# A change to a kernel

A Trainium2 kernel in raw Bass. Each change is traced through the code before it is run; then its result is given, and at the end why.

## The inputs

From the reference program:

~~~python
D_MODEL = 2048
BATCH = 1
SEQ = 256
DEPTH = 1
CHUNK = 64
HEAD_DIM = 128
N_HEADS_SB = 8
N_HEADS_CA = 8
W_SB = N_HEADS_SB * HEAD_DIM
W_CA = N_HEADS_CA * HEAD_DIM
LEFT_CHUNKS = 8
BAND = (LEFT_CHUNKS + 1) * CHUNK
REL_CLIP = 128
N_REL = REL_CLIP + CHUNK
Q_BLOCK = 128
D_FF = -(-8 * D_MODEL // (3 * 256)) * 256
D_PLE = 256
EPS = 1e-6
NEG = -1e30
IN_COLS = 3 * W_SB + 3 * W_CA + 2 * D_MODEL
DEPTH_2 = 2
N_MEM = 256
SC_WIDTH = 1024
SC_KERNEL = 3
SSD_HEADS = 32
SSD_HEAD_DIM = 64
SSD_WIDTH = SSD_HEADS * SSD_HEAD_DIM
SSD_STATE = 128
SSD_GROUPS = 4
SSD_CONV = 4
SSD_CHUNK = 128
SSD_CONV_DIM = SSD_WIDTH + 2 * SSD_GROUPS * SSD_STATE
DT_MIN = 0.001
DT_MAX = 0.1
MLA_HEADS = 16
MLA_Q_RANK = 768
MLA_KV_RANK = 512
MLA_NOPE = 128
MLA_ROPE = 64
MLA_V = 128
MLA_WIDTH = MLA_HEADS * MLA_V
ROPE_THETA = 10000.0
MEM_HEADS = 4
MEM_HEAD_DIM = 128
MEM_WIDTH = MEM_HEADS * MEM_HEAD_DIM
EVEN_IN = sum(EVEN_SPLITS)
EVEN_OUT = SC_WIDTH + SSD_WIDTH + MEM_WIDTH
def setup_inputs(seed=0):
    out = dict(first_inputs(seed))
    for name, value in second_inputs(seed + 1).items():
        if name != "x":
            out[name + "_2"] = value
    return out
def setup_inputs(seed=0):
    import zlib
    import numpy as np
    out = dict(_drawn_inputs(seed))
    spreads = {}
    factors = {'g_ple': 5.52,
     'mem_norm_w_2': 8.0,
     'ssd_conv_b_2': 6.653,
     'mem_k0_2': 3.869,
     'mem_v0_2': 3.078,
     'norm1_w_2': 6.241,
     'mla_q_norm_w_2': 8.0,
     'mla_kv_norm_w_2': 8.0,
     'mem_k1_2': 3.312}
    for name, (base, spread) in spreads.items():
        noise = np.random.default_rng([zlib.crc32(name.encode()), seed]).standard_normal(out[name].shape)
        drawn = base * np.exp(spread * noise) if base else spread * noise
        out[name] = __import__('jax').numpy.asarray(drawn.astype(out[name].dtype))
    for name, factor in factors.items():
        out[name] = (out[name] * factor).astype(out[name].dtype)
    return out
~~~

## The kernel

This version passes the check below. Parts that the changes do not touch are left out, as marked.

~~~python
from contextlib import ExitStack
import numpy as np
import concourse.bass as bass
from concourse import mybir
F32 = mybir.dt.float32
F32R = mybir.dt.float32r
I32 = mybir.dt.int32
ALU = mybir.AluOpType
ACT = mybir.ActivationFunctionType
AX = mybir.AxisListType
P = 128
TOK = 256
TH = TOK // P
D = 2048
NBW = 512
# ... lines 16 to 22 left out
HALF = 64
# ... lines 24 to 30 left out
L_SCALE = 192 ** -0.5
# ... lines 32 to 60 left out
def rows_of(ap, h):
    return ap.rearrange("p (b h n) -> p b h n", h=2, n=HALF)[:, :, h, :]
# ... lines 63 to 82 left out
def program(nc, io, ctx):
# ... lines 84 to 87 left out
    def sem(name):
        return ctx.enter_context(nc.semaphore(name))
# ... lines 90 to 96 left out
    END = WD + 88 * K
# ... lines 98 to 111 left out
    ident = place("ident", [P, P], F32, END + 20 * K)
# ... lines 113 to 121 left out
    qk_b = [place(f"qk_b{s}", [P, TOK // SQ, 2 * SQ], F32, at) for s, at in enumerate(HEAD_AT)]
    v_h = [place(f"v_h{s}", [P, TH, HD], F32, at + 2 * K) for s, at in enumerate(HEAD_AT)]
# ... lines 124 to 126 left out
    H3 = 3 * P
    kinds = ("sb", "ca")
    z = {k: place(f"z_{k}", [P, H3], F32, T0 + 10 * K + 1536 * n) for n, k in enumerate(kinds)}
    prob = {k: place(f"prob_{k}", [P, H3], F32, T0 + 13 * K + 1536 * n) for n, k in enumerate(kinds)}
    keep = place("keep", [P, H3], F32, T0 + 16 * K)
    drop = place("drop", [P, H3], F32, T0 + 18 * K)
    left = place("left", [P, H3], F32, T0 + 20 * K)
    p_t = [place(f"p_t{s}", [P, H3], F32, T0 + 22 * K + 1536 * s) for s in range(2)]
    sm = place("sm", [P, 8], F32, T0 + 29 * K)
    e_rows = place("e_rows", [8, H3], F32, T0 + 30 * K)
    bias = place("bias", [P, 8, H3], F32, T0 + 32 * K)
# ... lines 138 to 180 left out
    for n, at in enumerate((AT, WD + 60 * K)):
# ... lines 182 to 185 left out
    set_b = [[place(f"set{n}_b{x}", [P, TOK // SQ, P], F32, at[x]) for x in range(2)] for n, at in enumerate(SETS)]
    set_t = [[place(f"set{n}_t{x}", [P, 4, TOK], F32, at[2 + x]) for x in range(2)] for n, at in enumerate(SETS)]
# ... lines 188 to 193 left out
    (kr, cosn, sinn, ang, ang2, ang3, lz0, lz1, lp0, lp1, lpt0, lpt1) = row_of(
        WD + 73 * K, ("kr", [P, TH, 64], F32), ("cosn", [P, TH, 64], F32), ("sinn", [P, TH, 64], F32),
        ("ang", [P, TH, 64], F32), ("ang2", [P, TH, 64], F32), ("ang3", [P, TH, 64], F32),
        ("lz0", [P, H3], F32), ("lz1", [P, H3], F32), ("lp0", [P, H3], F32), ("lp1", [P, H3], F32),
        ("lpt0", [P, H3], F32), ("lpt1", [P, H3], F32))
    lz, lp, lpt = (lz0, lz1), (lp0, lp1), (lpt0, lpt1)
    kr_pad = place("kr_pad", [P, TH, 192], F32, WD + 76 * K)
    kr_t = place("kr_t", [P, 2, TOK], F32, END + 16 * K)
    lqk, q_b, lrope0 = row_of(
        XT + 3 * K, ("lqk", [P, 2, 2, TOK], F32), ("q_b", [P, TOK // SQ, 2 * SQ], F32), ("lrope0", [P, TH, P], F32))
    k_b = place("k_b", [P, TOK // SQ, 2 * SQ], F32, WD + 86 * K)
    lv = [place(f"lv{n}", [P, TH, HD], F32, XT + at * K) for n, at in enumerate((14, 10, 11))]
# ... lines 206 to 209 left out
    lr = (lr0, lr1)
    causal = place("causal", [P, H3], F32, END + 21 * K)
# ... lines 212 to 216 left out
    acc = [ctx.enter_context(nc.psum_tensor(f"acc{n}", [P, NBW], F32)) for n in range(4)]
    turn = [ctx.enter_context(nc.psum_tensor(f"turn{n}", [P, NBW], F32)) for n in range(2)]
    ps_s = ctx.enter_context(nc.psum_tensor("ps_s", [P, NBW], F32))
    ps_y = ctx.enter_context(nc.psum_tensor("ps_y", [P, NBW], F32))
# ... lines 221 to 301 left out
    l_rot, l_qr_ps, l_qk, l_qr, l_scores, l_z, l_max, l_exp, l_inv, l_pt_ps, l_pt, l_y_ps, l_y = (
# ... lines 303 to 320 left out
        n, at = divmod(b * units + k - RES_AT[stage][step], units)
# ... lines 322 to 328 left out
    def _(sp):
# ... lines 330 to 333 left out
        def load_mem_c(n):
            w = slice(2 * MEM_C[n][0], 2 * MEM_C[n][1])
# ... lines 336 to 355 left out
    def _(pool):
# ... lines 357 to 369 left out
        pool.memset(ident[:, :], 0.0).then_inc(zeroed, 1)
# ... lines 371 to 373 left out
        pool.affine_select(out=ident[:, :], in_=ident[:, :], compare_op=ALU.not_equal, fill=1.0, base=0,
# ... lines 375 to 387 left out
        for at in (0, TOK):
# ... lines 389 to 414 left out
        pool.dma_start(d_e[:, 0:H3], e_rows[:, :]).then_inc(bias_in, 16)
        pool.wait_ge(bias_in, 16)
        pool.dma_start(bass.AP(d_skew.tensor, 0, [[8 * 4 * P + 1, P], [4 * P, 8], [1, H3]]),
                       bass.AP(d_e.tensor, 0, [[0, P], [4 * P, 8], [1, H3]])).then_inc(bias_in, 16)
        pool.wait_ge(bias_in, 32)
        pool.dma_start(bias[:, :, 0:P], d_skew[:, :, TOK - 1:H3 - 1]).then_inc(bias_in, 16)
        pool.dma_start(bias[:, :, P:H3], d_skew[:, :, P - 1:H3 - 1]).then_inc(bias_in, 16)
        pool.wait_ge(bias_in, 64)
        pool.memset(bias[0:CHUNK, :, CHUNK:P], NEG).then_inc(bias_ready, 1)
        pool.memset(bias[0:CHUNK, :, H3 - CHUNK:H3], NEG).then_inc(bias_ready, 1)
# ... lines 425 to 598 left out
        for at in (0, TOK):
# ... lines 600 to 658 left out
                    pool.wait_ge(tile_moved[s], 16 * (STORED["ukv"] + 1 + 1))
                load_k(0)
                load_v(0)
                load_rope(1)
        all_stored(STORED["oout"])
        pool.wait_ge(m_yt_ps, 8)
        load_v(1)
        for j in range(1, 8):
            pool.wait_ge(l_qk, j)
            if j + 1 < 8:
                load_rope(j + 1)
            load_q(j)
            load_k(j)
            for J in (2 * j, 2 * j + 1):
                load_v(J)
        pool.wait_ge(l_tile, 4)
        pool.dma_start(fin[:, :], io["final_norm"].partition_broadcast(P)).then_inc(late_in, 16)
        pool.wait_ge(turn_lo, 2 * (TURN["oy"] + 3) + 2)
        for b in range(4):
            free = [] if b < 2 else [(sums_out, B0["oout"] + b + 1)]
            load_tile(halves(d_x4), At(b), b % 2, free)
        for t in range(TH):
            pool.wait_ge(mean_ready, 8 + t)
            pool.tensor_tensor(rstd[:, 14 + t:15 + t], mean[:, 14 + t:15 + t], expo[:, 0:1], ALU.pow)\
                .then_inc(rstd_ready, 1)
    @block.tensor
    def _(pe):
        def unit(u, src, chunk, bank, first, last, width=NBW):
            s = u.slot
            pe.wait_ge(hi_ready, u.times(1, 1))
            for c in range(UCH):
                w = slice(c * width, (c + 1) * width)
                for t in range(TH):
                    out = acc[2 * bank + t][:, 0:width]
                    for x in range(2):
                        nc.tensor.matmul(out, src[x][:, chunk + c, t * P:(t + 1) * P], w_hi[:, s, w],
                                         start=first and c == 0 and x == 0, stop=False)
            pe.wait_ge(lo_ready, u.times(1, 1 + RING))
            for c in range(UCH):
                w = slice(c * width, (c + 1) * width)
                for t in range(TH):
                    mm = nc.tensor.matmul(acc[2 * bank + t][:, 0:width], src[0][:, chunk + c, t * P:(t + 1) * P],
                                          w_lo[:, s, w], start=False, stop=last and c == UCH - 1)
            mm.then_inc(unit_used, 1)
        def last_units(u, src, chunk, bank):
            for t in range(TH):
                out = acc[2 * bank + t][:, :]
                for n in range(SPLIT_T):
                    if t == 0:
                        pe.wait_ge(lo_ready, u + n + 1 + RING)
                    for c in range(UCH):
                        w = slice(c * NBW, (c + 1) * NBW)
                        s = (u + n) % RING
                        k = (chunk + UCH * n) % 20 + c
                        a_hi = src[0][:, k, t * P:(t + 1) * P]
                        a_lo = src[1][:, k, t * P:(t + 1) * P]
                        nc.tensor.matmul(out, a_hi, w_hi[:, s, w], start=False, stop=False)
                        nc.tensor.matmul(out, a_hi, w_lo[:, s, w], start=False, stop=False)
# ... lines 717 to 727 stand in the diff
            pe.wait_ge(ready, value)
            for h in range(2):
                pe.wait_ge(turn_lo, n.times(2, h + 1))
                for c in range(2):
                    for t in range(TH):
                        at = (2 * h + c) * P
                        mm = nc.tensor.transpose(turn[h][:, (c * TH + t) * P:(c * TH + t + 1) * P],
                                                 src[:, t, at:at + P], ident[:, :])
                mm.then_inc(turned, 1)
        def source(turns, k):
            if k % 2 == 0:
                pe.wait_ge(turn_lo, 2 * (turns + k // 2) + 4)
        pe.sem_inc(unit_used, RING)
        pe.sem_inc(at_scores, 2)
        pe.sem_inc(at_y_ps, 2)
        pe.sem_inc(l_y_ps, 2)
        pe.sem_inc(turned, 16)
        pe.wait_ge(ones_ready, 1)
        for _ in range(AHEAD):
            nc.tensor.matmul(ps_s[:, 0:TOK], ones[:, 0:P], ones[:, :], start=True, stop=True)
        for b in range(4):
            pe.wait_ge(sums_out, B0["mem"] + b + 1)
            for k in range(8):
                pe.wait_ge(turn_lo, 2 * TURN["mem"] + 2 + k + 1)
                unit(At(U0["mem"] + 8 * b + k), mem_t, UCH * k, b % 2, k == 0, k == 7)
        pe.wait_ge(const_ready, 1)
        with pe.Fori(0, 6) as i:
            for b in range(2):
                pe.wait_ge(sums_out, blk("win", b, i).times(1, 1))
                for k in range(8):
                    source(TURN["x"], k)
                    unit(At(U0["win"] + 8 * b + k, i, 16), x_t, UCH * k, b, k == 0, k == 7)
        def attend(p, i):
            for j in range(4):
                J, m, s, kind = At(j, i, 4), At(j // 2, i, 2), j % 2, ("sb", "ca")[j % 2]
                if p == HEAD_AT_UNIT[j] + 1:
                    pe.wait_ge(at_qk, J.times(1, 2))
                    pe.wait_ge(at_z, J.times(1, 1))
                    q, k = qk_t[s][:, 0:TOK], qk_t[s][:, TOK:2 * TOK]
                    nc.tensor.matmul(ps_s[:, 0:P], q[:, 0:P], k[:, 0:P], start=True, stop=True)
                    nc.tensor.matmul(ps_s[:, P:H3], q[:, P:TOK], k, start=True, stop=True)\
                        .then_inc(at_scores, 1)
                if p == HEAD_AT_UNIT[j] + 5:
                    pe.wait_ge(at_prob[kind], m.times(1, 1))
                    pe.wait_ge(at_pt, J.times(1, 1))
                    turn_rows([prob[kind][:, c * P:(c + 1) * P] for c in range(3)]).then_inc(at_pt_ps, 1)
                if p == HEAD_AT_UNIT[j] + 6:
                    pe.wait_ge(at_pt, J.times(1, 2))
                    pe.wait_ge(at_y_lo, J.times(1, 1))
                    pe.wait_ge(at_loaded[j], At(0, i, 1).times(80, 80))
                    nc.tensor.matmul(ps_y[:, 0:TOK], v_h[j][:, 0, :], p_t[s][:, 0:TOK],
                                     start=True, stop=False)
                    nc.tensor.matmul(ps_y[:, P:TOK], v_h[j][:, 1, :], p_t[s][:, TOK:H3],
                                     start=False, stop=True).then_inc(at_y_ps, 1)
        for i in range(4):
            for b in range(2):
                pe.wait_ge(sums_out, blk("win", 12 + b, i).times(1, 1))
                for k in range(8):
# ... lines 786 to 794 left out
        for c in range(2):
            for t in range(TH):
                mm = nc.tensor.transpose(ps_s[:, (2 * c + t) * P:(2 * c + t + 1) * P],
                                         pl_row[:, t, c * P:(c + 1) * P], ident[:, :])
        mm.then_inc(pe_once, 1)
# ... lines 800 to 810 left out
        before = residual("mix", m_t, 8, TURN["mix"], TURN["ffn"], (sums_out, B0["mix"] + 3 + 3),
                          lambda: turn_tile(At(TURN["mix"] + 3), tile[0], tile_ready, 6))
# ... lines 813 to 820 left out
        def opening_pair(stage, src, turns, width=NBW):
            for q, (b, k) in enumerate(FIRST):
# ... lines 823 to 829 left out
        before = residual("ffo", ff_t, 22, TURN["ffo"], TURN["ple"], (sums_out, B0["ffo"] + 3 + 3), None)
# ... lines 831 to 834 left out
        before = residual("gate", x_t, 8, TURN["ple"], TURN["x3"], (tile_ready, 4 + 3 + 3), before)
        def mem_job(n, J, p):
            _, _, pr_, pt_, y_, th_, sm_ = mbuf[n]
            qkv_ = mqkv[n][J.k % len(mqkv[n])]
            if p == 1:
# ... lines 840 to 843 left out
                for t in range(TH):
                    mm = nc.tensor.matmul(ps_s[:, t * TOK:(t + 1) * TOK], set_t[n][0][:, j % 4, t * P:(t + 1) * P],
                                          set_t[n][1][:, j % 4, :], start=True, stop=True)
                mm.then_inc(m_scores, 1)
            if p == 4:
                pe.wait_ge(m_exp, J.times(1, 1))
                for k in range(2):
                    for t in range(TH):
                        mm = nc.tensor.transpose(turn[1][:, (2 * k + t) * P:(2 * k + t + 1) * P],
                                                 pr_[:, t * TOK + k * P:t * TOK + (k + 1) * P], ident[:, :])
                mm.then_inc(m_pt_ps, 1)
            if p == 5:
# ... lines 856 to 861 left out
                for t in range(TH):
                    for k in range(2):
                        mm = nc.tensor.matmul(ps_y[:, t * P:(t + 1) * P], pt_[:, (2 * k + t) * P:(2 * k + t + 1) * P],
                                              qkv_[:, 2, k, :], start=k == 0, stop=k == 1)
                mm.then_inc(m_y_ps, 1)
            if p == 7:
                pe.wait_ge(m_y, J.times(1, 1))
                for t in range(TH):
                    mm = nc.tensor.transpose(ps_y[:, TOK + t * P:TOK + (t + 1) * P], y_[:, t, :], ident[:, :])
                mm.then_inc(m_yt_ps, 1)
        def pair_of(stage, b0, i, per, units, src, chunk, beside=None, turns=None, before=None):
# ... lines 873 to 890 left out
        for c in range(16):
            w = slice(64 * c, 64 * c + 64)
            for x in range(2):
                mm = nc.tensor.matmul(ps_y[0:64, 0:TOK], w_hi[:, u.slot, w], x3_t[x][:, c, :],
                                      start=c == 0 and x == 0, stop=c == 15 and x == 1)
        mm.then_inc(unit_used, 1)
        def time_steps(p):
            if p == 1:
                pe.wait_ge(dt_v, 1)
                for t in range(TH):
                    for part in range(2):
                        mm = nc.tensor.matmul(ps_y[:, TOK + 32 * t:TOK + 32 * t + 32], dt_t[:, t * P:(t + 1) * P],
                                              ident[0:64, 32 * part:32 * part + 32], start=part == 0, stop=part == 1)
                mm.then_inc(pe_once, 1)
            if p == 5:
                pe.wait_ge(dt_v, 4)
                pe.wait_ge(mask_ready, 2)
                nc.tensor.matmul(ps_y[:, 64:128], tri[:, :], d_a[:, :], start=True, stop=True)
                nc.tensor.matmul(ps_y[:, 128:192], ones[:, 0:P], d_a[:, :], start=True, stop=True)\
                    .then_inc(pe_once, 1)
            if p == 7:
                pe.wait_ge(dt_v, 5)
                nc.tensor.transpose(ps_s[0:64, 0:P], acum[:, :], ident[:, :]).then_inc(pe_once, 1)
        pair_of("ez", 0, 0, 0, 8, x3_t, 0, time_steps)
        def ssd(p, g):
            n = At(g)
            if p == 7:
# ... lines 918 to 920 left out
                turn_rows([cv[:, c, t * P:(t + 1) * P] for t in range(TH) for c in range(4)]).then_inc(s_xt, 1)
                nc.tensor.transpose(ps_s[:, 0:P], cv[:, 4, 0:P], ident[:, :])
                for t in range(TH):
                    w = slice(t * P, (t + 1) * P)
                    mm = nc.tensor.matmul(ps_s[:, (1 + t) * P:(2 + t) * P], cv[:, 4, w], cv[:, 5, w],
                                          start=True, stop=True)
                mm.then_inc(s_cb, 1)
            if p == 10:
                pe.wait_ge(s_xde, n.times(1, 1))
                nc.tensor.matmul(ps_s[:, :], bm_t[:, :], xde[:, :], start=True, stop=True).then_inc(s_st, 1)
            if p == 12:
# ... lines 932 to 934 left out
                for t in range(TH):
                    for h in range(HG):
                        w = slice(h * SP_, (h + 1) * SP_)
                        for half in range(2):
                            r = slice(half * SP_, (half + 1) * SP_)
                            nc.tensor.matmul(turn[t][r, w], dec[:, t, h * P + half * SP_:h * P + (half + 1) * SP_],
                                             xdt[:, t, w], start=True, stop=True, tile_position=(0, half * SP_))
                pe.wait_ge(turn_lo, 2 * (TURN["sy"] + g) + 2)
                nc.tensor.matmul(ps_y[:, :], cv[:, 5, P:TOK], st[:, :], start=True, stop=True).then_inc(s_y, 1)
        def turn_group(p, n):
            for h in range(2):
                if p == (4 if n < 3 else 1) + 3 * h:
                    pe.wait_ge(s_tile, n + 1)
                    pe.wait_ge(turn_lo, 2 * (TURN["sy"] + n) + h + 2)
                    for c in range(2):
                        for t in range(TH):
                            at = (2 * h + c) * P
                            mm = nc.tensor.transpose(ps_y[:, (c * TH + t) * P:(c * TH + t + 1) * P],
                                                     yb[:, t, at:at + P], ident[:, :])
                    mm.then_inc(turned, 1)
# ... lines 955 to 960 left out
        for q, (b, k) in enumerate(EOUT_ORDER):
# ... lines 962 to 969 left out
            unit(At(U0["eout"] + q), z_t, UCH * k, (B0["eout"] + b) % 2, k == 0, k == 13)
        for b in range(2, 4):
            pe.wait_ge(sums_out, B0["eout"] + b + 1)
            for k in range(14):
                unit(At(U0["eout"] + 14 * b + k), z_t, UCH * k, (B0["eout"] + b) % 2, k == 0, k == 13)
        opening_pair("olow", x_t, TURN["x4"], OLW)
        pe.wait_ge(sums_out, B0["olow"] + 3)
        for k in range(8):
            unit(At(U0["olow"] + 16 + k), x_t, UCH * k, 0, k == 0, k == 7, OLW)
        def latents(h):
            if h == 0:
                pe.wait_ge(sums_out, B0["olow"] + 2 + 3)
            pe.wait_ge(lat_lo, h + 1)
            for c in range(2):
                for t in range(TH):
                    at = (2 * h + c) * P
                    mm = nc.tensor.transpose(turn[h % 2][:, (c * TH + t) * P:(c * TH + t + 1) * P],
                                             lat[:, t, at:at + P], ident[:, :])
            mm.then_inc(lat_ps, 1)
        def omem_beside(p):
            if p in (2, 4, 6, 8, 10):
                latents(p // 2 - 1)
            if p == 14:
                pe.wait_ge(r_kr, 1)
                for a in range(2):
                    at = 64 * (1 - a)
                    for t in range(TH):
                        mm = nc.tensor.transpose(ps_s[:, (a * TH + t) * P:(a * TH + t + 1) * P],
                                                 kr_pad[:, t, at:at + P], ident[:, :])
                mm.then_inc(pe_once, 1)
        pair_of("omem", 0, 0, 0, 8, x_t, 0, omem_beside)
        pe.wait_ge(lat_lo, 7)
        pe.wait_ge(act_once, 12)
        for b in range(6):
            n = B0["uq"] + b
            pe.wait_ge(sums_out, n + 1)
            for k in range(3):
                p = 3 * b + k
                for j in range(4):
                    mem_job(1, At(4 + j), p - 7 * j - 6)
                unit(At(U0["uq"] + p), lat_t, UCH * k, n % 2, k == 0, k == 2)
        for b in range(8):
            n = B0["ukv"] + b
            pe.wait_ge(sums_out, n + 1)
            for k in range(2):
                p = 2 * b + k
                for j in range(4):
                    mem_job(1, At(4 + j), 18 + p - 7 * j - 6)
                unit(At(U0["ukv"] + p), lat_t, 6 + UCH * k, n % 2, k == 0, k == 1)
        def latent_heads(p):
            if p == 0:
                mem_job(1, At(7), 7)
            for J in range(16):
                s, q = J % 2, p - 2 * J
                if q == 0 and J % 2 == 0:
                    pe.wait_ge(l_rot, J // 2 + 1)
                    pe.wait_ge(l_pt, J + 1)
                    for t in range(TH):
# ... lines 1028 to 1047 stand in the diff
                    pe.wait_ge(at_loaded[1 + J % 2], AT_LOADS + 16 * (J // 2 + 1))
                    v = lv[J % 3]
                    nc.tensor.matmul(ps_y[:, 0:P], lpt[s][:, 0:P], v[:, 0, :], start=True, stop=True)
                    nc.tensor.matmul(ps_y[:, P:TOK], lpt[s][:, P:TOK], v[:, 0, :],
                                     start=True, stop=False)
                    nc.tensor.matmul(ps_y[:, P:TOK], lpt[s][:, TOK:H3], v[:, 1, :],
                                     start=False, stop=True).then_inc(l_y_ps, 1)
            for n in range(3, 4):
                for h in range(2):
                    if p == GATED + 8 * n + 2 * h:
                        pe.wait_ge(l_tile, n + 1)
                        pe.wait_ge(turn_lo, 2 * (TURN["oy"] + n) + h + 2)
                        for c in range(2):
                            for t in range(TH):
                                at = n * NBW + (2 * h + c) * P
                                mm = nc.tensor.transpose(turn[0][:, (c * TH + t) * P:(c * TH + t + 1) * P],
                                                         ybuf[:, t, at:at + P], ident[:, :])
                        mm.then_inc(turned, 1)
        for b in range(4):
            n = B0["zc"] + b
            pe.wait_ge(sums_out, n + 1)
            for k in range(8):
                latent_heads(8 * b + k)
                unit(At(U0["zc"] + 8 * b + k), x_t, UCH * k, n % 2, k == 0, k == 7)
        pe.wait_ge(m_lo, 9)
        for b in range(4):
            n = B0["oout"] + b
            pe.wait_ge(sums_out, n + 1)
            for k in range(10 if b < 3 else 10 - SPLIT_T):
                if b == 0:
                    latent_heads(32 + k)
                    if k >= 2:
                        pe.wait_ge(turn_lo, 2 * TURN["oy"] + k - 1 + 2)
                unit(At(U0["oout"] + 10 * b + k), o_t, (16 + UCH * k) % 20, n % 2, k == 0, k == 9)
        last_units(U0["oout"] + 40 - SPLIT_T, o_t, 16 + UCH * (10 - SPLIT_T), (B0["oout"] + 3) % 2)
    @block.scalar
    def _(act):
        def split(u):
            act.wait_ge(raw_landed[u.slot], u.landed())
            act.wait_ge(unit_used, u.times(1, 1))
            nc.scalar.activation(w_hi[:, u.slot, :], raw[:, u.slot, :], ACT.Copy).then_inc(hi_ready, 1)
        def splits(stage, units, first, i, per, hook=None):
            for k in range(units):
                if hook:
                    hook(k)
                split(At(U0[stage] + first + k + LEAD, i, per))
        def summed(u):
            act.wait_ge(unit_used, u.times(1, 1 + RING))
        def high(n, dst, b, g=None):
            for h in range(2):
                act.wait_ge(turned, n.times(2, h + 1))
                if g is None:
                    at = dst[0][:, bass.ds(b.times(4, 2 * h), 2), :].rearrange("p c t -> p (c t)")
                    last = nc.scalar.activation(at, turn[h][:, :], ACT.Copy)
                else:
                    for c in range(2):
                        at = dst[0][:, bass.ds(b.times(4, 2 * h + c), 1), :].rearrange("p c t -> p (c t)")
                        last = nc.scalar.activation(at, turn[h][:, c * TOK:(c + 1) * TOK], ACT.Copy,
                                                    scale=gain[:, bass.ds(b.times(4, 2 * h + c + g), 1)])
                last.then_inc(turn_hi, 1)
        def high_blocks(n, src, dst, b, g=None):
# ... lines 1109 to 1137 left out
        def mem_high(k):
            for n, (first, _) in enumerate(MEM_C):
# ... lines 1140 to 1189 left out
        def attend(p, i):
            for j in range(4):
# ... lines 1192 to 1194 left out
                if p == HEAD_AT_UNIT[j] + 2 and kind == "ca":
                    act.wait_ge(at_max, m.times(1, 1))
                    for x, w in enumerate((slice(0, P), slice(P, H3))):
# ... lines 1198 to 1203 left out
                if p == HEAD_AT_UNIT[j] + 6:
                    act.wait_ge(at_y_ps, J.times(1, 3))
                    head = At(j // 2 + 8 * s, i, 2)
                    nc.scalar.activation(y_t[0][:, bass.ds(head.times(1), 1), :].rearrange("p c t -> p (c t)"),
                                         ps_y[:, 0:TOK], ACT.Copy).then_inc(at_y_hi, 1)
# ... lines 1209 to 1227 left out
        nc.scalar.activation(ple_t[0][:, :, :].rearrange("p c t -> p (c t)"), ps_s[:, :], ACT.Copy)\
            .then_inc(act_once, 1)
        def residual(stage, units, turns, dst, g, col, count, ready, before, gate=None):
# ... lines 1231 to 1266 left out
        before = residual("mix", 8, TURN["ffn"], x_t, 32, 16, 8, from_sums("mix"),
                          at_turn(lambda: high(At(TURN["mix"] + 3), m_t, At(3))))
# ... lines 1269 to 1290 left out
        before = residual("ffo", 22, TURN["ple"], x_t, 48, 24, 12, from_sums("ffo"),
                          lambda k: high_ffn(10, 0) if k == 8 else None)
# ... lines 1293 to 1308 left out
        before = residual("gate", 8, TURN["x3"], x3_t, 64, 40, 16, lambda b: (tile_ready, 4 + b + 3),
                          before, ple_gate)
        def scaled(u, bank, slot, stored, scale):
            summed(u)
            act.wait_ge(tile_moved[slot], stored)
            for t in range(TH):
                last = nc.scalar.activation(tile[slot][:, t, :], acc[2 * bank + t][:, :], ACT.Copy,
                                            scale=scale[:, t:t + 1])
            last.then_inc(sums_out, 1)
        def mem_job(n, J, p, dst, chunk):
            _, qk_, pr_, pt_, y_, th_, sm_ = mbuf[n]
            qkv_ = mqkv[n][J.k % len(mqkv[n])]
            if p == 2:
# ... lines 1322 to 1327 left out
                for t in range(TH):
                    last = nc.scalar.activation(pr_[:, t * TOK:(t + 1) * TOK], ps_s[:, t * TOK:(t + 1) * TOK],
# ... lines 1330 to 1332 left out
            if p == 7:
                act.wait_ge(m_yt_ps, J.times(1, 1))
                nc.scalar.activation(dst[0][:, bass.ds(chunk, 1), :].rearrange("p c t -> p (c t)"),
                                     ps_y[:, TOK:2 * TOK], ACT.Copy, scale=0.5).then_inc(m_hi, 1)
# ... lines 1337 to 1382 left out
        def ssd(p, g):
# ... lines 1384 to 1402 left out
            if p == 7:
                act.wait_ge(s_xt, n.times(1, 1))
                for h in range(2):
                    last = nc.scalar.activation(rows_of(xs[:, :, :].rearrange("p t n -> p (t n)"), h), turn[h][:, :],
                                                ACT.Copy)
                last.then_inc(s_xs, 1)
            if p == 10:
                act.wait_ge(s_st, n.times(1, 1))
                nc.scalar.activation(st[:, :], ps_s[:, :], ACT.Copy).then_inc(s_state, 1)
# ... lines 1412 to 1419 left out
        def high_group(p, n):
            for h in range(2):
                if p == (4 if n < 3 else 1) + 3 * h + 1:
                    act.wait_ge(turned, 2 * (TURN["sy"] + n) + h + 1)
                    for c in range(2):
                        ch = 4 * n + 2 * h + c
                        last = nc.scalar.activation(z_t[0][:, ch, :], ps_y[:, c * TOK:(c + 1) * TOK], ACT.Copy,
# ... lines 1427 to 1475 left out
        for b in range(3):
# ... lines 1477 to 1480 left out
            bank = (B0["olow"] + b) % 2
            for t in range(TH):
                last = nc.scalar.activation(lat[:, t, 448 * b:448 * (b + 1)], acc[2 * bank + t][:, 0:448],
# ... lines 1484 to 1492 left out
        for m, w in enumerate((slice(0, 768), slice(768, 1280))):
# ... lines 1494 to 1498 left out
        def omem_beside(p):
            if p in (2, 4, 6, 8, 10):
                h = p // 2 - 1
                act.wait_ge(lat_ps, h + 1)
                for c in range(2):
                    last = nc.scalar.activation(lat_t[0][:, 2 * h + c, :], turn[h % 2][:, c * TOK:(c + 1) * TOK],
                                                ACT.Copy, scale=gain[:, 112 + 2 * h + c:113 + 2 * h + c])
                last.then_inc(lat_hi, 1)
            if p == 14:
                act.wait_ge(pe_once, 7 - 2)
                nc.scalar.activation(kr_t[:, :, :].rearrange("p a t -> p (a t)"), ps_s[:, :], ACT.Copy).then_inc(act_once, 1)
# ... lines 1510 to 1529 left out
        def latent_heads(p):
            if p == 0:
                mem_job(1, At(7), 7, o_t, 19)
            for J in range(16):
                s, q = J % 2, p - 2 * J
                if q == 0:
                    if J % 2 == 0:
                        act.wait_ge(l_qr_ps, J // 2 + 1)
                        nc.scalar.activation(lr[J // 2 % 2][:, :], turn[1][:, 0:TOK], ACT.Copy).then_inc(l_qr, 1)
                if q == 1:
                    act.wait_ge(l_max, J + 1)
                    for x, w in enumerate((slice(0, P), slice(P, H3))):
                        last = nc.scalar.activation(lp[s][:, w], lz[s][:, w], ACT.Exp,
# ... lines 1543 to 1558 left out
            for n in range(3, 4):
                for h in range(2):
                    if p == GATED + 8 * n + 2 * h:
                        act.wait_ge(turned, 2 * (TURN["oy"] + n) + h + 1)
                        w = slice(4 * n + 2 * h, 4 * n + 2 * h + 2)
                        nc.scalar.activation(o_t[0][:, w, :].rearrange("p c t -> p (c t)"), turn[0][:, :],
                                             ACT.Copy).then_inc(turn_hi, 1)
        act.wait_ge(cc, 4)
        for n in range(4):
# ... lines 1568 to 1575 left out
            bank = (B0["zc"] + n) % 2
            for t in range(TH):
                nc.scalar.activation(tile[b][:, t, :], acc[2 * bank + t][:, :], ACT.Copy, scale=c4[:, t:t + 1])
                last = nc.scalar.activation(zgt[:, t, :], acc[2 * bank + t][:, :], ACT.Tanh,
# ... lines 1580 to 1601 left out
    def _(dve):
# ... lines 1603 to 1618 left out
        def low(n, dst, b, g=None):
            for h in range(2):
                dve.wait_ge(turn_hi, n.times(2, h + 1))
                if g is None:
                    w = bass.ds(b.times(4, 2 * h), 2)
                    last = nc.vector.tensor_tensor(
                        dst[1][:, w, :].rearrange("p c t -> p (c t)"), turn[h][:, :],
                        dst[0][:, w, :].rearrange("p c t -> p (c t)").bitcast(F32), ALU.subtract)
                else:
                    for c in range(2):
                        w = bass.ds(b.times(4, 2 * h + c), 1)
                        last = nc.vector.scalar_tensor_tensor(
                            out=dst[1][:, w, :].rearrange("p c t -> p (c t)"),
                            in0=turn[h][:, c * TOK:(c + 1) * TOK],
# ... lines 1633 to 1636 left out
        def turn_blocks(n, count, src, dst, landed=blocks_in):
# ... lines 1638 to 1641 left out
        def low_blocks(n, src, dst, b, g=None):
            dve.wait_ge(turn_hi, 2 * (n + 1))
            if g is None:
                w = slice(4 * b, 4 * b + 4)
# ... lines 1646 to 1679 left out
        dve.sem_inc(l_y, 1)
# ... lines 1681 to 1708 left out
        nc.vector.tensor_scalar(e_rows[:, P - 1 + N_REL:H3], ones[0:8, 0:H3 - N_REL - P + 1],
# ... lines 1710 to 1716 left out
        def attend(p, i):
            for j in range(4):
# ... lines 1719 to 1725 left out
                if p == HEAD_AT_UNIT[j] + 1:
# ... lines 1727 to 1731 left out
                    nc.vector.scalar_tensor_tensor(out=z[kind][:, :], in0=ps_s[:, 0:H3], scalar=SCALE,
                                                   in1=more, op0=ALU.mult, op1=ALU.add).then_inc(at_z, 1)
                    if kind == "ca":
                        dve.wait_ge(at_z, J.times(1, 2))
                        for x, w in enumerate((slice(0, P), slice(P, H3))):
# ... lines 1737 to 1739 left out
                if p == HEAD_AT_UNIT[j] + 2 and kind == "sb":
# ... lines 1741 to 1747 left out
                    nc.vector.tensor_tensor_scan(left[:, H3 - 1:P - 1:-1], ones[:, :],
                                                 drop[:, H3 - 1:P - 1:-1], 0.0,
# ... lines 1750 to 1753 left out
                if p == HEAD_AT_UNIT[j] + 3 and kind == "ca":
# ... lines 1755 to 1757 left out
                    for x, w in enumerate((slice(0, P), slice(P, H3))):
# ... lines 1759 to 1761 left out
                if p == HEAD_AT_UNIT[j] + 5:
                    dve.wait_ge(at_pt_ps, J.times(1, 1))
                    for h in range(2):
                        last = nc.vector.tensor_copy(rows_of(p_t[s][:, :], h), turn[h][:, 0:H3 // 2])
                    last.then_inc(at_pt, 1)
                if p == HEAD_AT_UNIT[j] + 6:
                    dve.wait_ge(at_y_hi, J.times(1, 1))
                    w = bass.ds(At(j // 2 + 8 * s, i, 2).times(1), 1)
                    nc.vector.tensor_tensor(
                        y_t[1][:, w, :].rearrange("p c t -> p (c t)"), ps_y[:, 0:TOK],
# ... lines 1772 to 1802 left out
        nc.vector.tensor_tensor(ple_t[1][:, :, :].rearrange("p c t -> p (c t)"), ps_s[:, :],
                                ple_t[0][:, :, :].rearrange("p c t -> p (c t)").bitcast(F32),
                                ALU.subtract).then_inc(ple_lo, 1)
        def residual(stage, units, turns, dst, g, add, before, norm_of=None):
# ... lines 1807 to 1842 left out
        before = residual("mix", 8, TURN["ffn"], x_t, 32, add_to("mix", 8),
                          at_turn(lambda: low(At(TURN["mix"] + 3), m_t, At(3))))
# ... lines 1845 to 1879 left out
        before = residual("ffo", 22, TURN["ple"], x_t, 48, add_to("ffo", 22), lambda k: next_ffn(k, 10, 0))
# ... lines 1881 to 1902 left out
        before = residual("gate", 8, TURN["x3"], x3_t, 64, ple_add, before, (3, 24, 16))
        def mem_job(n, J, p, dst, chunk):
            _, qk_, pr_, pt_, y_, th_, sm_ = mbuf[n]
            qkv_ = mqkv[n][J.k % len(mqkv[n])]
            if p == 1:
                dve.wait_ge(m_scores, J.times(1, 1))
                nc.vector.tensor_reduce(sm_[:, 0:2], ps_s[:, :].rearrange("p (t n) -> p t n", t=TH), AX.X,
# ... lines 1910 to 1918 left out
            if p == 4:
                dve.wait_ge(m_pt_ps, J.times(1, 1))
                nc.vector.tensor_copy(pt_[:, :], turn[1][:, :]).then_inc(m_pt, 1)
            if p == 5:
# ... lines 1923 to 1925 left out
                for t in range(TH):
                    last = nc.vector.scalar_tensor_tensor(out=y_[:, t, :], in0=ps_y[:, t * P:(t + 1) * P],
# ... lines 1928 to 1930 left out
            if p == 7:
                dve.wait_ge(m_hi, J.times(1, 1))
                nc.vector.scalar_tensor_tensor(
                    out=dst[1][:, bass.ds(chunk, 1), :].rearrange("p c t -> p (c t)"),
                    in0=ps_y[:, TOK:2 * TOK], scalar=0.5,
# ... lines 1936 to 1976 left out
        def time_steps(p):
            if p == 0:
                summed(At(U0["dt"]))
                nc.vector.tensor_copy(dt_t[:, :], ps_y[0:64, 0:TOK]).then_inc(dt_v, 1)
            if p == 2:
                dve.wait_ge(pe_once, 2)
                dve.wait_ge(cc, 3)
                for t in range(TH):
                    w = slice(32 * t, 32 * t + 32)
                    last = nc.vector.scalar_tensor_tensor(out=dtz[:, w], in0=ps_y[:, TOK + 32 * t:TOK + 32 * t + 32],
# ... lines 1987 to 1989 left out
            if p == 4:
# ... lines 1991 to 1994 left out
                for t in range(TH):
                    w = slice(32 * t, 32 * t + 32)
# ... lines 1997 to 1999 left out
            if p == 5:
                dve.wait_ge(pe_once, 3)
                nc.vector.tensor_copy(acum[:, :], ps_y[:, 64:128]).then_inc(dt_v, 1)
                dve.wait_ge(dt_v, 5)
                nc.vector.tensor_tensor(d_end[:, :], ps_y[:, 128:160], acum[:, 0:32], ALU.subtract)\
                    .then_inc(dt_v, 1)
            if p == 7:
                dve.wait_ge(pe_once, 4)
                nc.vector.tensor_copy(ac_t[:, :], ps_s[0:64, 0:P]).then_inc(dt_v, 1)
# ... lines 2009 to 2022 left out
        def ssd(p, g):
# ... lines 2024 to 2037 left out
            if p == 7:
                dve.wait_ge(s_cb, n.times(1, 1))
                nc.vector.tensor_copy(bm_t[:, :], ps_s[:, 0:P])
                for t in range(TH):
                    last = nc.vector.tensor_tensor(cbm[:, t, :], ps_s[:, (1 + t) * P:(2 + t) * P], tri[:, :],
# ... lines 2043 to 2070 left out
            if p == 12:
                dve.wait_ge(s_y, n.times(1, 1))
                dve.wait_ge(s_xd, n.times(1, 1))
                for t in range(TH):
                    nc.vector.tensor_tensor(yb[:, t, :], turn[t][:, :], xs[:, t, :], ALU.add)
                nc.vector.tensor_tensor(xdt[:, 1, :].rearrange("p (h d) -> p h d", h=HG),
                                        ps_y[:, :].rearrange("p (h d) -> p h d", h=HG),
# ... lines 2078 to 2094 left out
        def low_group(p, n):
            for h in range(2):
                if p == (4 if n < 3 else 1) + 3 * h + 1:
                    dve.wait_ge(turn_hi, 2 * (TURN["sy"] + n) + h + 1)
                    for c in range(2):
                        ch = 4 * n + 2 * h + c
                        last = nc.vector.scalar_tensor_tensor(
                            out=z_t[1][:, ch, :], in0=ps_y[:, c * TOK:(c + 1) * TOK], scalar=gain[:, 96 + ch:97 + ch],
# ... lines 2103 to 2115 left out
        def short(k, j):
# ... lines 2117 to 2152 left out
            if k == 9 * j + 13:
                dve.wait_ge(c_hi, j + 1)
                w = slice(20 + 4 * j, 24 + 4 * j)
# ... lines 2156 to 2158 left out
        def eout_add(b):
            dve.wait_ge(xin_landed[b % 2], 16 * (LOADED["eout"] + b // 2 + 1))
            dve.wait_ge(tile_moved[b % 2], 16 * (STORED["eout"] + b // 2 + 1))
            bank = (B0["eout"] + b) % 2
            for t in range(TH):
                last = nc.vector.scalar_tensor_tensor(out=tile[b % 2][:, t, :], in0=xin[b % 2][:, t, :],
                                                      scalar=rstd[:, 8 + t:9 + t], in1=acc[2 * bank + t][:, :],
# ... lines 2166 to 2174 left out
        for q, (b, k) in enumerate(EOUT_ORDER):
# ... lines 2176 to 2186 left out
        def tables(k):
# ... lines 2188 to 2209 left out
            if k == 2:
                for m, part_ in enumerate(TWO_PI):
# ... lines 2212 to 2239 left out
        nc.vector.memset(kr_pad[:, :, P:192], 0.0)
        nc.vector.tensor_tensor(kr_pad[:, :, 64:P], kr[:, :, :], ang2[:, :, :], ALU.add).then_inc(r_kr, 1)
        nc.vector.tensor_scalar(scal[:, :], rstd[:, 12:14], 0.5, None, ALU.mult).then_inc(cc, 1)
        dve.wait_ge(act_once, 11)
        for m, width in enumerate((768, 512)):
            nc.vector.tensor_scalar(mean[:, 16 + 2 * m:18 + 2 * m], stat[:, 56 + 2 * m:58 + 2 * m],
                                    1.0 / width, EPS, ALU.mult, ALU.add).then_inc(lat_ms, 1)
        def omem_beside(p):
            if p in (2, 4, 6, 8, 10):
                h = p // 2 - 1
                dve.wait_ge(lat_hi, h + 1)
                for c in range(2):
                    last = nc.vector.scalar_tensor_tensor(
                        out=lat_t[1][:, 2 * h + c, :], in0=turn[h % 2][:, c * TOK:(c + 1) * TOK],
                        scalar=gain[:, 112 + 2 * h + c:113 + 2 * h + c],
                        in1=lat_t[0][:, 2 * h + c, :].bitcast(F32), op0=ALU.mult, op1=ALU.subtract)
                last.then_inc(lat_lo, 1)
        def last_beside(p):
            omem_beside(p)
            if p == 15:
                turn_set(1)
        splits("omem", 16, 0, 0, 0, last_beside)
        for p in range(18):
            for j in range(4):
                mem_job(1, At(4 + j), p - 7 * j - 6, o_t, 16 + j)
            split(At(U0["uq"] + p + LEAD))
        def turn_pair(j):
            dve.wait_ge(at_loaded[0], AT_LOADS + 128 * (j + 1))
            for x, src in enumerate((q_b, k_b)):
                last = nc.vector.transpose(lqk[:, :, x, :].rearrange("p s (a i) -> p s a i", i=SQ),
                                           src[:, :, :].rearrange("p a (s i) -> p s a i", s=2))
            last.then_inc(l_qk, 1)
        def rotate(j):
            q_ = lrope[j % 2][:, :, :].rearrange("p t (a d) -> p t a d", a=2)
            swap = rswap[:, :, :].rearrange("p t (a d) -> p t a d", a=2)
            sin_, cos_ = (x[:, :, :].unsqueeze(2).to_broadcast([P, TH, 2, 64]) for x in (sinn, cosn))
            dve.wait_ge(at_loaded[3], AT_LOADS + 16 * (j + 1))
            for h in range(2):
                w, o = slice(32 * h, 32 * h + 32), slice(32 * (1 - h), 32 * (2 - h))
                last = nc.vector.tensor_tensor(swap[:, :, :, w], q_[:, :, :, o], sin_[:, :, :, w], ALU.mult)
            last.then_inc(l_rp, 1)
            dve.wait_ge(l_rp, 2 * j + 1)
            nc.vector.tensor_tensor(q_, q_, cos_, ALU.mult).then_inc(l_rp, 1)
            dve.wait_ge(l_rp, 2 * j + 2)
            nc.vector.tensor_tensor(q_, q_, swap, ALU.add).then_inc(l_rot, 1)
        for p in range(16):
            for j in range(4):
                mem_job(1, At(4 + j), 18 + p - 7 * j - 6, o_t, 16 + j)
            if p == 13:
                rotate(0)
            if p == 14:
                turn_pair(0)
            split(At(U0["ukv"] + p + LEAD))
        def latent_heads(p):
            if p == 0:
                mem_job(1, At(7), 7, o_t, 19)
            for J in range(16):
                s, q = J % 2, p - 2 * J
# ... lines 2298 to 2304 stand in the diff
                        last = nc.vector.tensor_reduce(sums[:, x:x + 1], lz[s][:, w], AX.X, ALU.max, negate=True)
                    last.then_inc(l_max, 1)
                if q == 2:
                    dve.wait_ge(l_exp, J + 1)
                    nc.vector.reciprocal(sums[:, 4:6], sums[:, 2:4]).then_inc(l_inv, 1)
# ... lines 2310 to 2316 stand in the diff
                    dve.wait_ge(l_inv, J + 1)
                    for t in range(TH):
                        y_ = ybuf[:, t, J // 4 * NBW:(J // 4 + 1) * NBW].rearrange("p (b c i) -> p b c i", b=4, i=SQ)
                        y_ = y_[:, :, J % 4, :] if J < 12 else ybuf[:, t, J * P:(J + 1) * P]
                        z_ = ps_y[:, t * P:(t + 1) * P]
                        last = nc.vector.tensor_scalar(y_, z_.rearrange("p (b i) -> p b i", i=SQ) if J < 12 else z_,
                                                       sums[:, 4 + t:5 + t], None, ALU.mult)
                    last.then_inc(l_y, 1)
            if p % 4 == 3 and (p + 1) // 4 < 8:
                rotate((p + 1) // 4)
                turn_pair((p + 1) // 4)
            for n in range(4):
                if p == GATED + 8 * n - 2:
                    dve.wait_ge(l_y, 4 * n + 5)
                    dve.wait_ge(l_zs, n + 1)
                    y_ = ybuf[:, :, n * NBW:(n + 1) * NBW]
                    nc.vector.scalar_tensor_tensor(out=y_, in0=tile[n % 2][:, :, :], scalar=0.5, in1=y_,
                                                   op0=ALU.mult, op1=ALU.mult).then_inc(l_tile, 1)
                if n < 3 and p == GATED + 8 * n + 4:
                    turn_blocks(TURN["oy"] + n, OUT_MOVES * (n + 1), o_b, o_r, heads_in)
                if n < 3 and p == GATED + 8 * n + 7:
                    low_blocks(TURN["oy"] + n, o_r, o_t, n)
                for h in range(2):
                    if n == 3 and p == GATED + 8 * n + 2 * h:
                        dve.wait_ge(turn_hi, 2 * (TURN["oy"] + n) + h + 1)
                        w = slice(4 * n + 2 * h, 4 * n + 2 * h + 2)
                        nc.vector.tensor_tensor(o_t[1][:, w, :].rearrange("p c t -> p (c t)"), turn[0][:, :],
                                                o_t[0][:, w, :].rearrange("p c t -> p (c t)").bitcast(F32),
                                                ALU.subtract).then_inc(turn_lo, 1)
        dve.wait_ge(mask_ready, 7)
        for n in range(4):
            splits("zc", 8, 8 * n, 0, 0, lambda k: latent_heads(8 * n + k))
            dve.wait_ge(sums_out, B0["zc"] + n + 3)
            nc.vector.scalar_tensor_tensor(out=tile[n % 2][:, :, :], in0=zgt[:, :, :], scalar=1.0,
                                           in1=tile[n % 2][:, :, :], op0=ALU.add, op1=ALU.mult).then_inc(l_zs, 1)
        def weighted(b, k):
            if k == 6:
                dve.wait_ge(squared, 29 + b)
                if b == 0:
                    dve.wait_ge(late_in, 48)
                nc.vector.tensor_tensor(res[:, b, :, :], res[:, b, :, :],
                                        fin[:, b * NBW:(b + 1) * NBW].unsqueeze(1).to_broadcast([P, TH, NBW]),
                                        ALU.mult).then_inc(fin_mul, 1)
        def oout_beside(b, k):
            if b == 0:
                latent_heads(32 + k)
            else:
                weighted(b - 1, k)
        def oout_add(b, t):
            bank = (B0["oout"] + b) % 2
            return nc.vector.tensor_tensor(natural(res[:, b, t, :]), natural(acc[2 * bank + t][:, :]),
                                           regrouped(xin[b % 2][:, t, :], b < BY_DVE["eout"]), ALU.add)
        for b in range(4):
            splits("oout", 10 if b < 3 else 10 - LEAD, 10 * b, 0, 0, lambda k: oout_beside(b, k))
            dve.wait_ge(xin_landed[b % 2], 16 * (LOADED["oout"] + b // 2 + 1))
            if b < 3:
                summed(At(U0["oout"] + 10 * b + 9))
                for t in range(TH):
# ... lines 2375 to 2460 left out
~~~

## The check

Each version is built for the chip and then run in the instruction-level simulator with its race detector on. The run must end, and the outputs must be finite and agree with the reference within bounds. A version can fail by a data race, a semaphore race, a deadlock, NaN or inf, wrong values, a read of memory that it has not written, or a refusal by the build. The simulator fills memory that was never written with NaN and refuses most reads of bytes that still belong to an earlier tile. The race detector takes semaphore waits and drains, with what follows from them, as order. Queue order serves between TensorE's matmuls and transposes, except in the row-tile case below; on another engine it does not order a compute instruction's write after an earlier compute instruction's read, whatever the distance. It also counts as data races, when nothing orders them, two engines on one PSUM bank and 32-partition quadrant, reads included; two matmuls from different row tiles of one tiling mode into one bank and quadrant; and two Pool instructions in which different Q7 cores both read or both write the same 16 partitions, the cores being counted from each operand's start partition. A wait on an engine's compute instruction covers its earlier compute instructions. Most reads of SBUF or PSUM bytes last written under another tensor's name are refused, padding included.

## Change 1, to the kernel above

~~~diff
--- before.py
+++ after.py
@@ -717,11 +717,11 @@
                         mm = nc.tensor.matmul(out, a_lo, w_hi[:, s, w], start=False,
                                               stop=n == SPLIT_T - 1 and c == UCH - 1)
                 mm.then_inc(unit_used, SPLIT_T // TH)
-        def turn_rows(blocks):
+        def turn_rows(blocks, banks=turn):
             for n, src in enumerate(blocks):
                 for h in range(2):
                     r = slice(HALF * h, HALF * (h + 1))
-                    mm = nc.tensor.transpose(turn[h][:, HALF * n:HALF * (n + 1)], src[r, :], ident[r, r],
+                    mm = nc.tensor.transpose(banks[h][:, HALF * n:HALF * (n + 1)], src[r, :], ident[r, r],
                                              tile_position=(HALF * h, 0))
             return mm
         def turn_tile(n, src, ready, value):
@@ -1028,20 +1028,26 @@
                         mm = nc.tensor.transpose(turn[1][:, t * P:(t + 1) * P], lrope[J // 2 % 2][:, t, :],
                                                  ident[:, :])
                     mm.then_inc(l_qr_ps, 1)
-                if q == 1:
+                if q == 1 and J % 2 == 0:
                     pe.wait_ge(l_qk, J // 2 + 1)
                     pe.wait_ge(l_qr, J // 2 + 1)
                     pe.wait_ge(l_z, J + 1)
-                    q_n, k_n, q_r = lqk[:, s, 0, :], lqk[:, s, 1, :], lr[J // 2 % 2]
-                    for out, qw, kw in ((ps_s[:, 0:P], slice(0, P), slice(0, P)),
-                                        (ps_s[:, P:H3], slice(P, TOK), slice(0, TOK))):
-                        nc.tensor.matmul(out, q_n[:, qw], k_n[:, kw], start=True, stop=False)
-                        mm = nc.tensor.matmul(out, q_r[:, qw], kr_t[:, s, kw], start=False, stop=True)
-                    mm.then_inc(l_scores, 1)
+                    q_r = lr[J // 2 % 2]
+                    parts = ((slice(0, P), slice(0, P), slice(0, P)), (slice(P, H3), slice(P, TOK), slice(0, TOK)))
+                    for at, qw, kw in parts:
+                        for e, bank in enumerate((ps_s, turn[0])):
+                            nc.tensor.matmul(bank[:, at], lqk[:, e, 0, qw], lqk[:, e, 1, kw], start=True, stop=False)
+                        for e, bank in enumerate((ps_s, turn[0])):
+                            r = slice(HALF * e, HALF * (e + 1))
+                            mm = nc.tensor.matmul(bank[:, at], q_r[r, qw], kr_t[r, e, kw], start=False, stop=True,
+                                                  tile_position=(HALF * e, 0))
+                    mm.then_inc(l_scores, 2)
                 if q == 3:
                     pe.wait_ge(l_exp, J + 1)
                     pe.wait_ge(l_qr, min((J + 1) // 2 + 1, 8))
-                    turn_rows([lp[s][:, c * P:(c + 1) * P] for c in range(3)]).then_inc(l_pt_ps, 1)
+                    pe.wait_ge(l_y, J + 1)
+                    turn_rows([lp[s][:, c * P:(c + 1) * P] for c in range(3)], (turn[1][:, :], ps_y[:, TOK:]))\
+                        .then_inc(l_pt_ps, 1)
                 if q == 4:
                     pe.wait_ge(l_pt, J + 3)
                     pe.wait_ge(l_y, J + 1)
@@ -2298,7 +2304,7 @@
                 sums = lsm[:, 8 * s:8 * s + 8]
                 if q == 1:
                     dve.wait_ge(l_scores, J + 1)
-                    nc.vector.scalar_tensor_tensor(out=lz[s][:, :], in0=ps_s[:, 0:H3], scalar=L_SCALE,
+                    nc.vector.scalar_tensor_tensor(out=lz[s][:, :], in0=(ps_s, turn[0])[s][:, 0:H3], scalar=L_SCALE,
                                                    in1=causal[:, :], op0=ALU.mult, op1=ALU.add).then_inc(l_z, 1)
                     dve.wait_ge(l_z, J + 2)
                     for x, w in enumerate((slice(0, P), slice(P, H3))):
@@ -2310,7 +2316,7 @@
                 if q == 3:
                     dve.wait_ge(l_pt_ps, J + 1)
                     for h in range(2):
-                        last = nc.vector.tensor_copy(rows_of(lpt[s][:, :], h), turn[h][:, 0:H3 // 2])
+                        last = nc.vector.tensor_copy(rows_of(lpt[s][:, :], h), (turn[1], ps_y)[h][:, TOK * h:TOK * h + H3 // 2])
                     last.then_inc(l_pt, 1)
                 if q == 4:
                     dve.wait_ge(l_y_ps, J + 3)
~~~

### Trace

1. The hunks, in order.
 - `turn_rows(blocks, banks=turn)`: the two destination banks become a parameter; other callers keep `turn`.
 - PE scores: run only for even J, both heads of the pair at once, into `ps_s` (e=0) and `turn[0]` (e=1). The rope part uses 64 rows with `tile_position=(HALF * e, 0)`. `l_scores` rises by 2.
 - PE probability transposes at q==3: added wait `l_y >= J+1`; destinations `turn[1]` and `ps_y[:, TOK:]`.
 - DVE q==1 reads `(ps_s, turn[0])[s]`.
 - DVE q==3 reads `turn[1][:, 0:192]` and `ps_y[:, 256:448]`.

2. Default callers of `turn_rows`. `attend` and `ssd` pass one argument, so `banks[h]` is `turn[h]`. The new caller passes two APs and slices them again; the kernel slices APs elsewhere, as in `y_[:, :, J % 4, :]`. For n=2 the columns are 128:192, inside both views. Closed.

3. Are the rope values unchanged with 64 rows? `kr_pad` holds `kr` + `ang2` in columns 64:128, with zeros in 128:192 and, by the use of the pad, in 0:64. For a=0 the transpose takes columns 64:192, so `kr_t[0:64, 0]` is the key and the other half zero. For a=1 it takes 0:128, so `kr_t[64:128, 1]` is the key. The new code uses `kr_t[r, e, kw]` with r=0:64 for e=0 and 64:128 for e=1, the non-zero halves. `q_r[r, qw]` takes the matching half of the pair. Only products with zero are dropped. Operands start at partitions 0 and 64, and the tile row agrees, as the Trainium skill's tensor engine page asks.

4. Accumulation. Part 1: full matmul into `ps_s[:, 0:128]` with start, full into `turn[0][:, 0:128]` with start, then a row tile adds to each. Part 2 repeats in columns 128:384. Could the part 2 start spoil part 1? The Trainium skill's PSUM page says start clears the bits of the bank and quadrants, not the data; part 1 is already complete in both banks. No group is left open across a start. 384 columns fit a bank of 512.

5. Do row tiles collide? Tile (0,0) writes only `ps_s` and tile (64,0) only `turn[0]`, so the two 64-row tiles never share a bank here. The full matmul before each covers all rows and belongs to another tiling mode than the 64-row ones; the check's conflict rule names tiles of one mode. The tensor engine page states that matmuls start and end in program order, and the full array overlaps either row group. In `turn_rows`, tile 0 goes to `turn[1]` and tile 64 to `ps_y`: again separate banks.

6. Score semaphores. J=0: PE needs `l_z >= 1`, the starting value implied by DVE's `wait_ge(l_z, J + 2)` after its own increment. `l_scores` goes 0 to 2. DVE J=0 waits 1, J=1 waits 2; both are met by the pair's increment. J=2 at p=5: PE needs `l_z >= 3`, so z of J=0 and J=1 has been read from `ps_s` and `turn[0]`. J=14 at p=29: `l_z >= 15`, `l_scores` to 16; J=15 waits 16. Rewriting either bank is therefore ordered after both reads. The dropped wait for odd J guarded a second write to `ps_s` that no longer exists.

7. Does early reading of the odd head's operands precede their writes? `lqk` for both slots is written by one `turn_pair`, counted by `l_qk >= J//2+1`; `lr` is covered by `l_qr >= J//2+1`. Overwriting `lqk` by `turn_pair(1)` at DVE p=3 comes after DVE's wait `l_scores >= 2` in that same p, which covers all reads of the pair. `lr[j % 2]` is rewritten by ACT after a later `l_qr_ps`, which covers PE's earlier matmuls. Ordered.

8. Other use of `turn[0]`. Before: `latents` for even h; PE waits `lat_lo >= 7` before uq, after ACT and DVE have read. Mem jobs use `turn[1]`. After: the n=3 tile transposes wait `l_tile >= 4`, and DVE reaches that only past `l_y >= 17`, hence past all 16 heads. Closed.

9. `ps_y[:, TOK:]`, the riskiest move, because y lives in columns 0:256 of the same bank and DVE reads it. PE q==3 of J waits `l_y >= J+1`. `l_y` starts at 1 by `dve.sem_inc(l_y, 1)`, so J=1 at p=5 needs 2, meaning head 0's y read at DVE p=4 is over. J=15 at p=33 needs 16, head 14. PE's y matmul for J then waits `l_pt >= J+3`; with `l_pt` starting at 2 (from the printed J+1 and J+3 pattern) this means DVE has copied J from `ps_y`. So neither direction has PE against DVE in this bank.

10. First trip on `ps_y[:, TOK:]`: mem job 7 at p=0 has its y transpose there, read by ACT (`m_hi`) and DVE. At p=3 `l_y >= 1` is already met. Does anything order those reads? PE waits `l_exp >= 1`; ACT's exp comes after `l_max >= 1`; DVE's `l_max` follows its p=0 mem job read, which itself waited on `m_hi`. The chain covers both.

11. `turn[1]`. The lrope transposes at p=4 wait `l_pt >= 3`: head 0 copied. Head 1's `turn_rows` at p=5 waits `l_qr >= 2`: ACT has read pair 1. Head 2 at p=7 follows PE's p=6 wait `l_pt >= 4`, head 1 copied. Head 15 waits `l_qr >= 8`. ACT and DVE reads are separated by these waits.

12. Can the new wait close a cycle? PE at p=2J+3 needs DVE's q==4 of J-1 at p=2J+2, which needs `l_y_ps` issued by PE at p=2J+2. At a block edge, p=9 needs DVE past its `sums_out` wait after p=7; that needs PE's units up to 7, already issued. DVE's splits run ahead over units PE has finished. No cycle.

13. DVE operands: each instruction has one PSUM tensor input; sizes 384 and 192 match the former ones. No space is added.

14. Lines left out may contain other waits on `l_scores`; no printed line shows one that the earlier step by 2 would break. The forecast is a pass, with the transposes into `ps_y[:, TOK:]` as the riskiest access, closed by `pe.wait_ge(l_y, J + 1)` before and `pe.wait_ge(l_pt, J + 3)` after; the remaining doubt is the mix of full and 64-row matmuls in one bank.

Verdict before the run: it passes the check (chance of passing: 85 in 100).

### Result

The version passed the check. It also gave the right result on a Trainium2 chip.

## Why change 1 passed

A near version failed with a data race:

~~~text
PsumBankConflict: PSUM bank conflict (core 0): DVE READ(ps_y) and the earlier PE WRITE(ps_y) both use PSUM bank 7, partitions 0-31, and nothing orders them: the earlier instruction is PE instruction #10818 and engine DVE is only synchronized with PE instructions through #10798.
Prior Instruction I-11214 :  PE Matmult out=[dt.float32@ps_y_set+384:[[512, 128], [1, 64]]] in=[dt.float32@ident_71_set+8256:[[128, 64], [1, 64]], dt.float32@lp1_200_set+24832:[[384, 64], [1, 128]]] start_tensor_calc=True stop_tensor_calc=True is_transpose=True tile_size=(64, 128) tile_position=(64, 0)  update:S[l_pt_ps]++1
[cut]
~~~

From that version to this one:

~~~diff
--- before.py
+++ after.py
@@ -1046,4 +1046,5 @@
                     pe.wait_ge(l_exp, J + 1)
                     pe.wait_ge(l_qr, min((J + 1) // 2 + 1, 8))
+                    pe.wait_ge(l_y, J + 1)
                     turn_rows([lp[s][:, c * P:(c + 1) * P] for c in range(3)], (turn[1][:, :], ps_y[:, TOK:]))\
                         .then_inc(l_pt_ps, 1)
~~~

The riskiest place is `ps_y`. The old `turn_rows` wrote both `turn` banks; the new call puts its second half in `ps_y[:, TOK:]`, in the bank whose columns 0:256 hold y. At p=2J+3 PE transposes head J there, while DVE reads y of head J-1 at p=2J+2. The near version had no PE wait for that read, since `l_exp` and `l_qr` do not cover it.

The message names the last transpose of an odd head (`lp1`, `ps_y` column 384, `l_pt_ps`) as PE #10818, with DVE synchronized only through #10798. The pair is likely the y read of the head before. The count fits if 16 chunks over 8 units give two per unit: y matmul at #10798, two `lrope` transposes, 12 unit matmuls, six transposes.

`pe.wait_ge(l_y, J + 1)` closes it: `l_y` starts at 1, so J+1 means that head J-1 has been read. In the other direction, `pe.wait_ge(l_pt, J + 3)` holds the y matmul until DVE has copied the probabilities.

The deciding rule is in the check and in the Trainium skill's PSUM page: two engines on one bank and quadrant must be ordered, disjoint columns and reads included. The near version on a chip is not run.

The trace in hindsight. The forecast was right. Step 9 decided it: it found PE and DVE meeting in one `ps_y` bank, counted `l_y` from 1, and closed both directions. The near version's message confirms that the `l_y` wait is needed. Step 3 took the zeros in columns 0:64 of `kr_pad`, and step 9 the start value 2 of `l_pt`, from left-out lines; both are inferred. The doubt of step 14, full and 64-row matmuls accumulating in one bank, is settled for this kernel by the right result on the chip as well as in the simulator.

To carry over. When a change moves a matmul or transpose output into free columns of a PSUM bank that already serves another tile, check that each engine's reads of the other columns are awaited before the new write, and the new tile's reads before the next write there.
